# A change to a kernel

A Trainium2 kernel in Tile for eight cores. Each change is traced through the code before it is run; then its result is given, and at the end why.

## The inputs

From the reference program:

~~~python
D_MODEL = 1024
BATCH = 1
SEQ = 512
DEPTH = 1
CONV_DIM = 512
CONV_WIDTH = 31
GLA_HEADS = 4
GLA_DK = 128
GLA_DV = 256
GLA_LOWRANK = 16
GLA_TAU = 16.0
GLA_CHUNK = 64
QK_DIM = GLA_HEADS * GLA_DK
V_DIM = GLA_HEADS * GLA_DV
N_BRANCH = 2
N_GROUPS = 4
EXPERTS_PER_GROUP = 8
N_EXPERTS = N_GROUPS * EXPERTS_PER_GROUP
TOP_K = 2
D_EXPERT = 512
EPS = 1e-6
N_MOD = 6
IN_SIZES = (2 * CONV_DIM, QK_DIM, QK_DIM, V_DIM, V_DIM, GLA_LOWRANK, N_BRANCH * D_MODEL)
IN_DIM = 2 * CONV_DIM + 2 * QK_DIM + 2 * V_DIM + GLA_LOWRANK + N_BRANCH * D_MODEL
kernel_name = "hybrid_conv_gla_hmoe_adaln_block"
_drawn_inputs = setup_float32
def setup_float32(seed: int = 0) -> dict:
    key = jax.random.key(0)
    ks = jax.random.split(key, 32)
    f32 = jnp.float32
    L, D = DEPTH, D_MODEL
    def nrm(k, shape, scale):
        return jax.random.normal(k, shape, f32) * scale
    def gain(k, shape):
        return 1.0 + 0.05 * jax.random.normal(k, shape, f32)
    return {
        "x": jax.random.normal(ks[0], (BATCH, SEQ, D), f32),
        "c": jax.random.normal(ks[1], (BATCH, D), f32),
        "w_ada": nrm(ks[2], (L, D, N_MOD * D), 0.5 * D ** -0.5),
        "b_ada": nrm(ks[3], (L, N_MOD * D), 0.02),
        "g_norm1": gain(ks[4], (L, D)),
        "w_in": nrm(ks[5], (L, D, IN_DIM), D ** -0.5),
        "w_dw": nrm(ks[6], (L, CONV_WIDTH, 1, CONV_DIM), CONV_WIDTH ** -0.5),
        "b_dw": nrm(ks[7], (L, CONV_DIM), 0.02),
        "g_conv_ln": gain(ks[8], (L, CONV_DIM)),
        "b_conv_ln": nrm(ks[9], (L, CONV_DIM), 0.02),
        "w_conv_pw": nrm(ks[10], (L, CONV_DIM, D), CONV_DIM ** -0.5),
        "b_conv_pw": nrm(ks[11], (L, D), 0.02),
        "w_a2": nrm(ks[12], (L, GLA_LOWRANK, QK_DIM), GLA_LOWRANK ** -0.5),
        "b_a2": nrm(ks[13], (L, QK_DIM), 0.02),
        "g_gla_norm": gain(ks[14], (L, V_DIM)),
        "w_gla_o": nrm(ks[15], (L, V_DIM, D), V_DIM ** -0.5),
        "w_out": nrm(ks[16], (L, D, D), D ** -0.5),
        "g_norm2": gain(ks[17], (L, D)),
        "w_router_g": nrm(ks[18], (L, D, N_GROUPS), D ** -0.5),
        "b_router_g": nrm(ks[19], (L, N_GROUPS), 0.01),
        "w_router_e": nrm(ks[20], (L, D, N_EXPERTS), D ** -0.5),
        "b_router_e": nrm(ks[21], (L, N_EXPERTS), 0.01),
        "w1": nrm(ks[22], (L, N_EXPERTS, D, D_EXPERT), D ** -0.5),
        "w3": nrm(ks[23], (L, N_EXPERTS, D, D_EXPERT), D ** -0.5),
        "w2": nrm(ks[24], (L, N_EXPERTS, D_EXPERT, D), D_EXPERT ** -0.5),
        "w_ada_f": nrm(ks[25], (D, 2 * D), 0.5 * D ** -0.5),
        "b_ada_f": nrm(ks[26], (2 * D,), 0.02),
        "g_final": gain(ks[27], (D,)),
    }
def setup_float32(seed=0):
    import zlib
    import numpy as np
    out = dict(_drawn_inputs(seed))
    spreads = {}
    factors = {'b_ada': 3.148,
     'g_norm1': 4.174,
     'b_dw': 8.0,
     'g_conv_ln': 6.823,
     'b_conv_ln': 23.778,
     'b_conv_pw': 23.677,
     'b_a2': 8.0,
     'g_gla_norm': 7.477,
     'g_norm2': 3.353,
     'b_router_g': 8.0,
     'b_router_e': 31.064}
    for name, (base, spread) in spreads.items():
        noise = np.random.default_rng([zlib.crc32(name.encode()), seed]).standard_normal(out[name].shape)
        drawn = base * np.exp(spread * noise) if base else spread * noise
        out[name] = __import__('jax').numpy.asarray(drawn.astype(out[name].dtype))
    for name, factor in factors.items():
        out[name] = (out[name] * factor).astype(out[name].dtype)
    return out
def setup_inputs():
    return {k: jnp.asarray(v).astype(jnp.bfloat16) for k, v in setup_float32(0).items()}
~~~

## The kernel

This version passes the check below. Parts that the changes do not touch are left out, as marked.

~~~python
import numpy as np
import concourse.bass as bass
import concourse.tile as tile
from concourse import mybir
from concourse.replica_groups import CoreAddress, get_dma_mask_from_physical, logical_to_physical_core_id
F32, F16, BF = mybir.dt.float32, mybir.dt.float16, mybir.dt.bfloat16
AF = mybir.ActivationFunctionType
OP = mybir.AluOpType
G8 = [list(range(8))]
ALL = ("core_a", "core_b", "hbm")
D, S, CAP = 1024, 512, 64
EPS = 1e-6
def input_shard_spec():
    return {
        "c": (None, ALL),
        "w_ada": (None, ALL, None),
        "w_ada_f": (ALL, None),
        "w_dw": (None, None, None, ALL),
        "b_dw": (None, ALL),
        "g_conv_ln": (None, ALL),
        "b_conv_ln": (None, ALL),
        "w_conv_pw": (None, None, ALL),
# ... lines 23 to 30 left out
    }
def _pack(cols, dt):
    off, parts, o = {}, [], 0
    for k, v in cols.items():
        off[k] = (o, v.shape[1])
        o += v.shape[1]
        parts.append(v)
    return np.concatenate(parts, 1).astype(dt), off
def _consts():
# ... lines 40 to 52 left out
    a = {
# ... lines 54 to 63 left out
        "pos": np.tile((np.arange(64)[:, None] < np.arange(64)[None, :]) * 1.0, (2, 2)),
        "iota": np.tile(np.arange(1, CAP + 1)[None, :], (128, 1)),
# ... lines 66 to 72 left out
    def __init__(self, eng, tc):
        self._e, self._tc = eng, tc
    def __getattr__(self, n):
        f = getattr(self._e, n)
        def g(*a, **k):
            r = f(*a, **k)
            if hasattr(r, "ins"):
                self._tc.keep_in_program_order(r)
            return r
        return g
def kernel(tc: tile.TileContext, ins: dict, outs: list) -> None:
    nc = tc.nc
    V, A, T, P, SP = (Pin(e, tc) for e in (nc.vector, nc.scalar, nc.tensor, nc.gpsimd, nc.sync))
# ... lines 86 to 100 left out
    ):
        def t(shape, dt, name, tag=None, bufs=1):
            return sb.tile(shape, dt, name=name, tag=tag or name, bufs=bufs)
        def tmp(name, p=128, dt=F32):
            return sb.tile([p, 512], dt, name=name, tag="tmp", bufs=8)
        def ps(shape, dt=F32, name="p"):
            return pp.tile(shape, dt, name=name, tag="ps", bufs=8)
        loads = []
        def after(load, what):
            tc.add_manual_dep(load.ins, what.ins.name, mybir.DependencyInfo(mybir.DependencyClass.Sync, mybir.DependencyReason.DATA), reason="order of exchanges and loads")
        def ld(out_, in_, window=4):
            r_ = SP.dma_start(out=out_, in_=in_)
            if window and len(loads) >= window:
                tc.add_manual_dep(r_.ins, loads[-window].ins.name, mybir.DependencyInfo(mybir.DependencyClass.Sync, mybir.DependencyReason.DATA), reason="paced")
            if window:
                loads.append(r_)
            return r_
        modr = t([32, 512], F32, "modr")
        modr2 = t([96, 512], F32, "modr2")
        lnr = t([16, 512], F16, "lnr")
        oga = t([128, 8, 512], F16, "oga")
        ogr = [oga[:, 4 * i:4 * i + 4].rearrange("p a (b f) -> p (a b) f", b=2) for i in range(2)]
        ogf_ = oga[:].rearrange("p a f -> p (a f)").bitcast(BF)
        yr = [ogf_[:, 0:2048].rearrange("p (r f) -> p r f", r=8), ogf_[:, 2048:4096].rearrange("p (r f) -> p r f", r=8)]
        u2a = t([128, 8, 512], F16, "u2a")
        u2r = u2a[:]
        zall = u2a[:, 0:4].rearrange("p a (b f) -> p (a b) f", b=2)
        fr = [u2a[:, 4 * i:4 * i + 4].rearrange("p a (b f) -> p (a b) f", b=2).bitcast(BF) for i in range(2)]
        mTr = t([128, 8, 64], F16, "mTr")
        cbr = t([128, 8, 4], F32, "cbr")
        shared = [modr, modr2, lnr, oga, u2a, mTr, cbr]
        cA = t(list(cA_.shape), F16, "cA")
        cB = t(list(cB_.shape), F32, "cB")
        cC = t([32, 4], F32, "cC")
        kA = {k: cA[:, o:o + n] for k, (o, n) in oA.items()}
        kB = {k: cB[:, o:o + n] for k, (o, n) in oB.items()}
        ident, ones = kA["ident"], kA["ones"]
        x_sb = t([128, 4, 1024], BF, "x_sb", tag="w1_2")
        csb = t([128, 1], BF, "csb")
# ... lines 140 to 146 left out
        def table(func):
            A.activation(out=dm[:], in_=eps[0:1], func=func)
# ... lines 149 to 156 left out
        def win(c0, n):
            return w_in[0, :, bass.ds(c0, n)].rearrange("(k p) f -> p k f", p=128)
        wqk = t([128, 8, 256], BF, "wqk", tag="w2_1")
        wv = t([128, 8, 256], BF, "wv", tag="w3_1")
        wcr = t([128, 2, 8, 128], BF, "wcr")
# ... lines 162 to 172 left out
        small += [(brr[:, 0:4], ins["b_router_g"][:, :]), (brr[:, 4:36], ins["b_router_e"][:, :])]
        small += [(xo[64 * hf:64 * hf + 64, :].rearrange("p (i f) -> p i f", i=2), ins["x"][0, bass.ds(pid * 64, 64), :].rearrange("p (i h f) -> p i h f", i=2, h=2)[:, :, hf]) for hf in range(2)]
        small = iter(small)
        def little():
            for d_, s_ in [next(small, (None, None))]:
                if d_ is not None:
                    ld(d_, s_, 0)
        ld(cA[:], cAd[:], 0)
        ld(csb[:], ins["c"].rearrange("o (p f) -> (o p) f", p=128), 0)
# ... lines 182 to 188 left out
        P.dma_start(out=vt[8:9, :], in_=ins["g_gla_norm"][:, :])
        P.dma_start(out=vt[9:10, :], in_=ins["b_conv_pw"][:, :])
        for n_, k_ in enumerate(("b_dw", "g_conv_ln", "b_conv_ln")):
            P.dma_start(out=vt[10 + n_:11 + n_, :].rearrange("o (t f) -> o t f", t=2), in_=ins[k_].unsqueeze(1).to_broadcast([1, 2, 64]) if hasattr(ins[k_], "unsqueeze") else ins[k_][:, :].unsqueeze(1).to_broadcast([1, 2, 64]))
        P.dma_start(out=vt[16:32, 0:64], in_=ins["w_dw"][0, 0:31:2, 0, :])
        P.dma_start(out=vt[17:32, 64:128], in_=ins["w_dw"][0, 1:31:2, 0, :])
        cc_cm = tc.collective(replica_groups=G8, shared_outs=[x_[:] for x_ in shared], sems=18)
        cc = cc_cm.__enter__()
        sems = iter(cc.sems)
        def gather(dst, src, pat):
            s = next(sems)
            inc = cc.remote_dma_broadcast_einops(dst, src, remote_sem=s, repeat=pat)
            cc.wait_inc(s, inc, acquire=[dst])
        def a2a(dst, src, pat):
            s = next(sems)
            inc = cc.remote_dma_broadcast_einops(dst, src, remote_sem=s, rearrange=pat)
            cc.wait_inc(s, inc, acquire=[dst])
        wz = ps([128, 512], name="wz")
        def warm(n):
            for _ in range(n):
                T.matmul(wz[:], lhsT=ident, rhs=cA[:, 0:512], start=True, stop=True)
        warm(6)
        th = t([128, 1], F32, "cth")
        A.activation(out=th[:], in_=csb[:], func=AF.Tanh, scale=0.5)
        ch = t([128, 1], F32, "chalf")
        V.tensor_scalar(out=ch[:], in0=csb[:], scalar1=0.5, scalar2=None, op0=OP.mult)
        ca = t([128, 1], F32, "ca")
        V.scalar_tensor_tensor(out=ca[:], in0=th[:], scalar=1.0, in1=ch[:], op0=OP.add, op1=OP.mult)
        ca32 = t([128, 32], F16, "ca32")
        V.tensor_copy(out=ca32[:], in_=ca[:].to_broadcast([128, 32]))
        ARS = AF.Abs_reciprocal_sqrt
        def mod_partial(wt, dst, eng=None):
            pm = ps([128, 512], name="pm")
            for j in range(4):
                last = T.matmul(pm[32 * j:32 * j + 32, :], lhsT=ca32[:], rhs=wt[:, 512 * j:512 * j + 512], start=True, stop=True, tile_position=(0, 32 * j))
            if eng is V:
                V.tensor_copy(out=dst, in_=pm[:])
            else:
                A.copy(out=dst, in_=pm[:])
            return last
# ... lines 229 to 232 left out
        junk2 = t([128, 1024], F16, "junk2")
# ... lines 234 to 236 left out
        def norm(i):
            V.tensor_scalar(out=xn[:, i], in0=x_sb[:, i], scalar1=rsx[:, i:i + 1], scalar2=None, op0=OP.mult)
# ... lines 239 to 265 left out
        A.activation(out=xn[:, 1], in_=x_sb[:, 1], func=AF.Copy, scale=rsx[:, 1:2])
# ... lines 267 to 271 left out
        def transposes(i):
            for k in range(8):
                T.transpose(xT[k // 2][:, k % 2, 128 * i:128 * i + 128], xn[:, i, 128 * k:128 * k + 128], ident)
# ... lines 275 to 278 left out
        A.copy(out=vT[:], in_=pvt[:])
# ... lines 280 to 294 left out
        V.scalar_tensor_tensor(out=A1[:].rearrange("p (j i) -> p j i", j=2), in0=pv[:, 2:4, :], scalar=1.0, in1=g1s.rearrange("p (j i) -> p j i", j=2), op0=OP.add, op1=OP.mult)
        V.tensor_copy(out=sh1[:].rearrange("p (j i) -> p j i", j=2), in_=pv[:, 0:2, :])
        uT = t([128, 8, 512], F16, "uT")
# ... lines 298 to 303 left out
        V.tensor_scalar(out=lgh[:, 0:2], in0=vT[:, 11:13], scalar1=0.5, scalar2=None, op0=OP.mult)
        V.tensor_scalar(out=lgh[:, 2:3], in0=vT[:, 11:12], scalar1=-0.5, scalar2=None, op0=OP.mult)
        V.tensor_scalar(out=gh[:], in0=ggl, scalar1=0.5, scalar2=None, op0=OP.mult)
# ... lines 307 to 312 left out
        wpw = t([128, 8, 128], BF, "wpw")
        wgo = t([128, 8, 128], BF, "wgo")
# ... lines 315 to 320 left out
        def ld1(tile_, w, e):
            src = ins[w][0, e].rearrange("(k p) f -> p k f", p=128)
            k_, f_ = src.shape[1:]
            for j in range(k_):
                for c in range(0, f_, 512):
                    ld(tile_[:, j, c:c + 512], src[:, j, c:c + 512], 7)
# ... lines 327 to 335 left out
        for _ in range(2):
# ... lines 337 to 366 left out
        def projT(w, c0, name, order=range(8), mid=None):
            p_ = ps([128, 512], name=name)
            for n_, k in enumerate(order):
                T.matmul(p_[:], lhsT=w[:, k, c0:c0 + 128], rhs=uT[:, k], start=(n_ == 0), stop=(n_ == 7))
                if n_ == 3 and mid is not None:
                    mid()
            return p_
# ... lines 374 to 380 left out
        A.activation(out=a1[:], in_=pa[:], func=AF.Identity, bias=kA["e16"])
        pg = ps([128, 4, 128], name="pg")
        ls = t([128, 4, 128], F16, "ls")
        def decay_logits():
            for i in range(4):
                T.matmul(pg[:, i], lhsT=a1[:, 128 * i:128 * i + 128], rhs=wa2f[:], start=True, stop=True)
        pc = projT(wcg, 0, "pc", mid=decay_logits)
        A.activation(out=ls[:], in_=pg[:], func=AF.Softplus, scale=-1.0)
        table(AF.Exp)
        sg = tmp("sg", 64)
        A.activation(out=sg[:], in_=pc[64:128, :], func=AF.Tanh, scale=0.5)
        V.scalar_tensor_tensor(out=zp[0:64, 30:542], in0=sg[:], scalar=1.0, in1=pc[0:64, :], op0=OP.add, op1=OP.mult)
        dg = t([128, 16, 64], F16, "dg")
        P.tensor_tensor(out=dg[:], in0=kA["dident"].unsqueeze(1).to_broadcast([128, 16, 64]), in1=vT[:, 16:32].unsqueeze(2).to_broadcast([128, 16, 64]), op=OP.mult)
        P.tensor_copy(out=zp[64:128, 31:543], in_=zp[0:64, 30:542])
        pk = projT(wqk, 128, "pk")
        k16 = t([128, 3, 128], F16, "k16")
        A.copy(out=k16[:], in_=pk.rearrange("p (c i) -> p c i", c=4)[:, 0:3])
# ... lines 399 to 412 left out
        V.tensor_copy(out=bsm[:], in_=pb[:, :, 63:64])
        c2s = (slice(0, 2), slice(2, 4))
        for c2 in c2s:
# ... lines 416 to 418 left out
        A.activation(out=e1[:, 0:2], in_=bc[:, 0:2], func=AF.Exp)
        A.activation(out=e2[:, 0:2], in_=bc[:, 0:2], func=AF.Exp, scale=-1.0)
        A.activation(out=el, in_=prv[:], func=AF.Exp)
        A.activation(out=e1[:, 2:4], in_=bc[:, 2:4], func=AF.Exp)
        A.activation(out=e2[:, 2:4], in_=bc[:, 2:4], func=AF.Exp, scale=-1.0)
        A.activation(out=em[:, 0].unsqueeze(2), in_=bsm[:], func=AF.Exp)
        A.activation(out=em[:, 1].unsqueeze(2), in_=pb[:, :, 127:128], func=AF.Exp)
# ... lines 426 to 433 left out
        for c2 in c2s:
# ... lines 435 to 437 left out
        A.activation(out=zc[:], in_=pz[:], func=AF.Identity, scale=0.5, bias=bdw)
        zq = t([128, 256], BF, "zq")
        A.activation(out=zq[:], in_=zc[:], func=AF.Square)
        V.tensor_tensor(out=klt[:], in0=pkt[:], in1=el, op=OP.mult)
# ... lines 442 to 444 left out
        aT = t([128, 4, 128], F16, "aT")
        V.tensor_tensor(out=aT[:], in0=pat[:], in1=kA["mask"].unsqueeze(1).to_broadcast([128, 4, 128]), op=OP.mult)
# ... lines 447 to 454 left out
        idb = t([128, 128], BF, "idb")
        P.tensor_copy(out=idb[:], in_=ident)
        iotaM = t([128, CAP, 32], F16, "iotaM")
        P.tensor_copy(out=iotaM[:], in_=kA["iota"].unsqueeze(2).to_broadcast([128, CAP, 32]))
# ... lines 459 to 481 left out
        A.copy(out=st[:], in_=pst[:])
        V.tensor_copy(out=u0, in_=pu[:, 0])
# ... lines 484 to 487 left out
        P.tensor_tensor(out=va[:], in0=muv, in1=muv, op=OP.mult)
        P.tensor_tensor(out=va[:], in0=ex2, in1=va[:], op=OP.subtract)
        P.tensor_scalar(out=va[:], in0=va[:], scalar1=0.0, scalar2=EPS, op0=OP.max, op1=OP.add)
        V.tensor_scalar(out=ny[:].bitcast(I32), in0=va[:].bitcast(I32), scalar1=1, scalar2=None, op0=OP.logical_shift_right)
        V.tensor_scalar(out=ny[:].bitcast(I32), in0=ny[:].bitcast(I32), scalar1=-1, scalar2=0x5F3759DF, op0=OP.mult, op1=OP.add)
# ... lines 493 to 497 left out
        P.tensor_tensor(out=y8[:, 4:8], in0=muv, in1=y8[:, 0:4], op=OP.mult)
        A.activation(out=Ts[0], in_=pu[:, 0], func=AF.Copy, scale=emm[:, 1:2])
        V.scalar_tensor_tensor(out=Ss[:, 0], in0=u0, scalar=eml[:, 1:2], in1=pu[:, 1], op0=OP.mult, op1=OP.add)
        A.activation(out=Ts[1], in_=Ss[:, 0], func=AF.Copy, scale=emm[:, 2:3])
        V.scalar_tensor_tensor(out=Ss[:, 1], in0=Ss[:, 0], scalar=eml[:, 2:3], in1=pu2[:], op0=OP.mult, op1=OP.add)
        A.activation(out=Ts[2], in_=Ss[:, 1], func=AF.Copy, scale=emm[:, 3:4])
        pr = projT(wr_, 0, "pr")
        ths = tmp("ths")
        A.activation(out=ths[:], in_=pr[:], func=AF.Tanh, scale=0.5)
        sr = tmp("sr")
        V.scalar_tensor_tensor(out=sr[:], in0=ths[:], scalar=1.0, in1=pr[:], op0=OP.add, op1=OP.mult)
        po = [ps([128, 4, 128], name=f"po{h_}") for h_ in range(2)]
        plm = ps([128, 2, 256], name="plm")
        def po_half(h_):
            hs_ = slice(128 * h_, 128 * h_ + 128)
            for i in range(4):
                if h_ == 1 and i == 2:
                    ln_rows()
                T.matmul(po[h_][:, i], lhsT=v[:, i, hs_], rhs=aT[:, i], start=True, stop=(i == 0))
                if i > 0:
                    T.matmul(po[h_][:, i], lhsT=Ts[i - 1][:, hs_], rhs=qe[:, i], start=False, stop=True)
        def ln_rows():
            for si in range(2):
                for i in range(4):
                    th_ = i // 2
                    T.matmul(plm[64 * th_:64 * th_ + 64, si, 128 * (i % 2):128 * (i % 2) + 128], lhsT=ident[0:8, 4 * si + i:4 * si + i + 1].to_broadcast([8, 64]), rhs=yT[:], start=True, stop=True, tile_position=(0, 64 * th_))
# ... lines 524 to 529 left out
        V.tensor_copy(out=mhl[0:12, :], in_=pvs[0:12, :])
        V.tensor_tensor(out=mhl[32:44, :], in0=pvs[0:12, :], in1=mhl[0:12, :], op=OP.subtract)
# ... lines 532 to 534 left out
        A.copy(out=yT[:], in_=pyT[:])
# ... lines 536 to 539 left out
        A.activation(out=o2[:, 0], in_=po[0].rearrange("p c i -> p (c i)"), func=AF.Square)
        table(ARS)
        A.activation(out=o2[:, 1], in_=po[1].rearrange("p c i -> p (c i)"), func=AF.Square)
        zn = t([128, 256], F16, "zn")
        zb = t([128, 256], F16, "zb")
        V.scalar_tensor_tensor(out=ogf[:], in0=po[0].rearrange("p c i -> p (c i)"), scalar=gh[:], in1=sr[:], op0=OP.mult, op1=OP.mult)
        V.scalar_tensor_tensor(out=zn[:], in0=zc[:], scalar=lgh[:, 0:1], in1=plm[:, 0], op0=OP.mult, op1=OP.mult)
        V.scalar_tensor_tensor(out=zn[:], in0=plm[:, 1], scalar=lgh[:, 2:3], in1=zn[:], op0=OP.mult, op1=OP.add)
# ... lines 548 to 558 left out
        V.tensor_scalar(out=zb[:], in0=zn[:], scalar1=lgh[:, 1:2], scalar2=None, op0=OP.add)
        tz = t([128, 256], F16, "tz")
        A.activation(out=tz[:], in_=zn[:], func=AF.Tanh, bias=lgh[:, 1:2])
# ... lines 562 to 576 left out
        vnames = ["ga1", "sh2", "sc2", "ga2", "shf", "scf"]
        def mod_vec(n, gain=False, late=False):
            vi = vnames.index(n)
            def rows(dst, lhs, rhs):
                for i in range(2):
                    for hf in range(2):
                        T.matmul(dst[64 * hf:64 * hf + 64, 256 * i:256 * i + 256], lhsT=lhs(i), rhs=rhs[:, 256 * hf:256 * hf + 256], start=True, stop=True, tile_position=(0, 64 * hf))
# ... lines 584 to 689 left out
        mx = t([128, 8], F32, "mx")
        V.max(out=mx[:], in_=lemf)
        w2nd = t([128, 1], F32, "w2nd")
        A.activation(out=w2nd[:], in_=mx[:, 0:1], func=AF.Exp, scale=-1.0, bias=mx[:, 1:2])
# ... lines 694 to 698 left out
        em2 = t([128, 32], F32, "em2")
        after(expert_loads[46], V.scalar_tensor_tensor(out=em2[:], in0=top[:, 1], scalar=w2nd[:], in1=top[:, 0], op0=OP.mult, op1=OP.max, accum_out=den[:]))
        comb = t([128, 32], F32, "comb")
        V.reciprocal(out=den[:], in_=den[:])
        V.tensor_scalar(out=comb[:], in0=em2[:], scalar1=den[:], scalar2=gm[:, 3:4], op0=OP.mult, op1=OP.mult)
        a2a(cbr[:], comb[:].rearrange("p (s e) -> p s e", s=8), "R p S e -> S p R e")
        for hf in range(2):
            A.copy(out=g2s[:, hf], in_=pg2[hf][:])
        for f_, _ in evac:
            f_()
        hh = t([128, 2, 512], BF, "hh", tag="qe")
        P.tensor_copy(out=hh[:, 0], in_=h[:])
        P.tensor_tensor(out=hh[:, 1], in0=h[:], in1=hh[:, 0], op=OP.subtract)
        cbf = cbr[:].rearrange("p r e -> p (r e)")
        mk = t([128, 32], F16, "mk")
        V.tensor_scalar(out=mk[:], in0=cbf, scalar1=0.0, scalar2=None, op0=OP.is_gt)
        ppos = ps([128, 32], name="ppos")
        T.matmul(ppos[:], lhsT=kA["pos"][0:64, :], rhs=mk[0:64, :], start=True, stop=False)
        for r in range(1, 8):
            T.matmul(ppos[:, 4 * r:32], lhsT=ones[0:64, :], rhs=mk[0:64, 0:32 - 4 * r], start=False, stop=(r == 7))
        posm = t([128, 32], F16, "posm")
        V.scalar_tensor_tensor(out=posm[:], in0=ppos[:], scalar=1.0, in1=mk[:], op0=OP.add, op1=OP.mult)
        Pm = t([128, CAP, 32], F16, "Pm", tag="uT")
        for rg in (slice(0, 8), slice(8, 16), slice(16, 24), slice(24, 32)):
            V.tensor_tensor(out=Pm[:, :, rg], in0=iotaM[:, :, rg], in1=posm[:, rg].unsqueeze(1).to_broadcast([128, CAP, 8]), op=OP.is_equal)
        c16r = t([128, 32], F16, "c16r")
        V.tensor_copy(out=c16r[:], in_=cbf)
        Pw = t([128, 32, CAP], F16, "Pw", tag="iotaM")
        Pr = Pm[:].rearrange("p s (r e) -> p r e s", r=8)
        pcn = ps([1, 32], name="pcn")
        T.matmul(pcn[:], lhsT=ones[0:64, 0:1], rhs=mk[0:64, :], start=True, stop=True)
        evac[1][1]()
        cn4 = t([1, 4], F32, "cn4")
        cni = t([1, 5], mybir.dt.int32, "cni")
        V.tensor_reduce(out=cn4[:], in_=pcn[:].rearrange("p (r e) -> p e r", r=8), axis=mybir.AxisListType.X, op=OP.add)
        V.tensor_reduce(out=cni[:, 4:5], in_=cn4[:], axis=mybir.AxisListType.X, op=OP.max)
        V.tensor_copy(out=cni[:, 0:4], in_=cn4[:])
        P.tensor_tensor(out=Pw[:], in0=Pm[:].rearrange("p s c -> p c s"), in1=c16r[:].unsqueeze(2).to_broadcast([128, 32, CAP]), op=OP.mult)
        Pwr = Pw[:].rearrange("p (r q j) s -> p r q (j s)", r=8, q=2)
        xg = t([128, 8, 256], F16, "xg", tag="wcr")
        kcol = lambda hf, q: 4 * (q // 2) + 2 * hf + q % 2
        for q in range(4):
            px = [ps([128, 256], name=f"px{hf}") for hf in range(2)]
            for r in range(8):
                for hf in range(2):
                    T.matmul(px[hf][:], lhsT=u2r[64 * hf:64 * hf + 64, r, 128 * q:128 * q + 128], rhs=Pr[64 * hf:64 * hf + 64, r], start=(r == 0), stop=(r == 7), tile_position=(64 * hf, 0))
            V.tensor_copy(out=xg[:, kcol(0, q)], in_=px[0][:])
            A.copy(out=xg[:, kcol(1, q)], in_=px[1][:])
        hid = t([128, 4, 4, 64], F16, "hid", tag="v")
        ye = t([128, 2, 2, 512], BF, "ye")
        PT = t([128, 2, 8, 64], F16, "PT", tag="dg")
        def up(e):
            ph = ps([128, 2, 4, 64], name="ph")
            for a_, wt in ((0, w1t[e]), (1, w3t[e])):
                for f in range(4):
                    for k in (0, 2, 1, 3, 4, 6, 5, 7):
                        T.matmul(ph[:, a_, f], lhsT=wt[:, k, 128 * f:128 * f + 128], rhs=xg[:, k, 64 * e:64 * e + 64], start=(k == 0), stop=(k == 7))
            tt = tmp("tt")[:, 0:256].rearrange("p (f s) -> p f s", f=4)
            sl = tmp("sl")[:, 0:256].rearrange("p (f s) -> p f s", f=4)
            A.activation(out=tt, in_=ph[:, 0], func=AF.Tanh, scale=0.5)
            V.scalar_tensor_tensor(out=sl, in0=tt, scalar=1.0, in1=ph[:, 0], op0=OP.add, op1=OP.mult)
            V.scalar_tensor_tensor(out=hid[:, e], in0=sl, scalar=0.5, in1=ph[:, 1], op0=OP.mult, op1=OP.mult)
        def overflow():
            with tc.If(most > CAP):
                inside = V.memset(ypx[:], 0.0)
                after(inside, last_down)
                with tc.For_i(0, 4, 1) as e:
                    mine = nc.values_load(cni[0:1, bass.ds(e, 1)], min_val=0, max_val=512)
                    with tc.If(mine > CAP):
                        for w_, n_ in ((w1t[0], "w1"), (w3t[0], "w3"), (w2t[0], "w2")):
                            src = ins[n_][0, bass.ds(e, 1)].rearrange("o (k p) f -> p (o k) f", p=128)
                            k_ = src.shape[1]
                            for j in range(0, k_, k_ // 4):
                                SP.dma_start(out=w_[:, j:j + k_ // 4], in_=src[:, j:j + k_ // 4])
                        pe8 = tmp("pe8")[:, 0:8].unsqueeze(2)
                        ce8 = tmp("ce8")[:, 0:8].unsqueeze(2)
                        V.tensor_copy(out=pe8, in_=posm[:].rearrange("p (r e) -> p r e", r=8)[:, :, bass.ds(e, 1)])
                        V.tensor_copy(out=ce8, in_=c16r[:].rearrange("p (r e) -> p r e", r=8)[:, :, bass.ds(e, 1)])
                        with tc.For_i(CAP, mine, CAP):
                            one_pass(pe8, ce8)
            return inside
        def one_pass(pe8, ce8):
            V.tensor_scalar(out=pe8, in0=pe8, scalar1=float(-CAP), scalar2=None, op0=OP.add)
            banks = [ps([128, 512], name=f"ob{i}") for i in range(3)]
            turn = [0]
            def bank(p, dt=F32):
                turn[0] += 1
                bk = banks[turn[0] % 3]
                return (bk[:] if dt is F32 else bk[:].bitcast(dt))[0:p]
# ... lines 788 to 801 left out
            V.tensor_copy(out=xe, in_=pxt)
            pho = [bank(64) for i in range(2)]
            for i, wt in enumerate((w1t[0], w3t[0])):
                for k in range(8):
                    T.matmul(pho[i], lhsT=xe[:, k], rhs=wt[:, k, :], start=(k == 0), stop=(k == 7))
            tt, sl = tmp("tto", 64), tmp("slo", 64)
            A.activation(out=tt[:], in_=pho[0], func=AF.Tanh, scale=0.5)
            V.scalar_tensor_tensor(out=sl[:], in0=tt[:], scalar=1.0, in1=pho[0], op0=OP.add, op1=OP.mult)
            hs_ = tt[:].bitcast(F16)[:, 0:512]
            V.scalar_tensor_tensor(out=hs_, in0=sl[:], scalar=0.5, in1=pho[1], op0=OP.mult, op1=OP.mult)
            pht = bank(128, F16)[:, 0:256].rearrange("p (k s) -> p k s", k=4)
            for f in range(4):
                T.transpose(pht[:, f], hs_[:, 128 * f:128 * f + 128], ident[0:64, 0:64])
            hT = xe[:, 0:4]
            V.tensor_copy(out=hT, in_=pht)
            yo = xs.bitcast(BF).rearrange("p h f -> p (h f)")
            for hf in range(2):
                pyo = bank(64)
                for f in range(4):
                    T.matmul(pyo, lhsT=hT[:, f], rhs=w2t[0][:, f, 512 * hf:512 * hf + 512], start=(f == 0), stop=(f == 3))
                V.tensor_tensor(out=yo[:, 512 * hf:512 * hf + 512], in0=pyo, in1=g2s[0:64, hf], op=OP.mult)
            pwt = bank(64, F16)[:, 0:512].rearrange("p (k s) -> p k s", k=8)
            for r in range(8):
                T.transpose(pwt[:, r], ow[0:64, r], ident[0:64, 0:64])
            wT = oh[0:64]
            V.tensor_copy(out=wT, in_=pwt)
            for r in range(8):
                pso = bank(128)
                for hf in range(2):
                    T.matmul(pso[64 * hf:64 * hf + 64], lhsT=wT[:, r], rhs=yo.rearrange("p (c h f) -> p c h f", c=2, h=2)[:, :, hf], start=True, stop=True, tile_position=(0, 64 * hf))
                V.tensor_tensor(out=ypx[:, r], in0=ypx[:, r], in1=pso, op=OP.add)
        cols = (slice(0, 256), slice(256, 512))
        def down(q, c):
            pe_ = ps([128, 512], name="pye")
            for f in range(4):
                for j in range(2):
                    e = 2 * q + j
                    r_ = T.matmul(pe_[64 * j:64 * j + 64], lhsT=hid[:, e, f], rhs=w2t[e][:, f, 512 * c:512 * c + 512], start=(f == 0), stop=(f == 3), tile_position=(0, 64 * j))
            V.tensor_tensor(out=ye[:, q, c], in0=pe_[:], in1=g2s[:, c], op=OP.mult)
            return r_
        up(0)
        most = nc.values_load(cni[:, 4:5], min_val=0, max_val=512)
        up(1)
        up(2)
        ppt = [ps([128, 2, 4, 64], F16, name=f"ppt{i}") for i in range(2)]
        for q in range(2):
            for r in range(8):
                p0 = 64 * (r % 2)
                T.transpose(ppt[r % 2][:, q, r // 2], Pwr[p0:p0 + 64, r, q], ident[p0:p0 + 64, p0:p0 + 64], tile_position=(p0, 0))
        for i in range(2):
            (V.tensor_copy, A.copy)[i](out=PT[:, :, i::2], in_=ppt[i][:])
        up(3)
        down(0, 0)
        down(0, 1)
        last_down = down(1, 0)
        h2 = t([128, 512], F32, "h2", tag="ke")
        yall = t([128, 4096], BF, "yall", tag="uT")
        ypt = [yall[:, 2048 * c:2048 * c + 2048].rearrange("p (r f) -> p r f", r=8) for c in range(2)]
        ypx = t([128, 8, 512], BF, "ypx", tag="w1_1")
        P.memset(ypx[:, 0, 0:1], 0.0)
        inside = overflow()
        def scatter(dst, c, s_, qs=(0, 1)):
            for q in qs:
                for hf in range(2):
                    r_ = T.matmul(dst[64 * hf:64 * hf + 64], lhsT=PT[:, q, s_], rhs=ye[:, q, c, 256 * hf:256 * hf + 256], start=(q == 0), stop=(q == 1), tile_position=(0, 64 * hf))
            return r_
        for c in range(2):
            ahead = [ps([128, 256], name="pys") for _ in range(4)]
            for s_ in range(4):
                scatter(ahead[s_], c, s_, (0,))
            for s_ in range(8):
                if s_ == 4 and c == 0:
                    down(1, 1)
                py_ = ahead[s_] if s_ < 4 else ps([128, 256], name="pys")
                scatter(py_, c, s_, (1,) if s_ < 4 else (0, 1))
                (A.copy, V.tensor_copy)[s_ % 2 == 0](out=ypt[c][:, s_], in_=py_[:])
            with tc.If(most > CAP):
                V.tensor_tensor(out=ypt[c], in0=ypt[c], in1=ypx[:, :, cols[c]], op=OP.add)
            a2a(yr[c], ypt[c], "R p S f -> S p R f")
        sqf = t([128, 2], F32, "sqf")
        prf = ps([128, 1], name="prf")
        pyts = [ps([128, 512], name=f"pyt{c2}")[:, 0:cols[c2].stop - cols[c2].start] for c2 in range(2)]
        for c2, cs in enumerate(cols):
            for i in range(2):
                T.matmul(pyts[c2], lhsT=idb[:], rhs=hh[:, i, cs], start=(i == 0), stop=False)
        table(ARS)
        for c2, cs in enumerate(cols):
            pyt = pyts[c2]
            for r in range(8):
                T.matmul(pyt, lhsT=idb[:], rhs=yr[c2][:, r], start=False, stop=(r == 7))
            A.activation(out=junk2[:, cs], in_=pyt, func=AF.Square, accum_out=sqf[:, c2:c2 + 1])
            V.tensor_tensor(out=h2[:, cs], in0=pyt, in1=vecs["scf"][:, cs], op=OP.mult)
        for c2 in range(2):
            T.matmul(prf[:], lhsT=kB["pair"], rhs=sqf[:, c2:c2 + 1], start=(c2 == 0), stop=(c2 == 1))
        rsf = t([128, 1], F32, "rsf")
        A.activation(out=rsf[:], in_=prf[:], func=ARS, scale=1.0 / D, bias=eps[:])
        fins = []
        for c2 in range(2):
            cs = slice(256 * c2, 256 * c2 + 256)
            fin = fr[c2][:, 0]
            V.scalar_tensor_tensor(out=fin, in0=h2[:, cs], scalar=rsf[:], in1=vecs["shf"][:, cs], op0=OP.mult, op1=OP.add)
            fins.append(fin)
        fsem = [next(sems) for _ in range(4)]
        for arm in tc.SwitchCoreId([mybir.EngineType.Pool], n=128):
            me = arm.logical % 8
            phys = [logical_to_physical_core_id(arm.logical - me + r, arm.node_id_4) for r in range(8)]
            root = CoreAddress.from_physical(phys[0])
            masks = [get_dma_mask_from_physical(phys[r], phys[0]) for r in range(1, 8)]
            for n_ in range(4):
                c2, hp = n_ // 2, slice(64 * (n_ % 2), 64 * (n_ % 2) + 64)
                if me:
                    cc.remote_dma(fr[c2][hp, me], fins[c2][hp], remote_sem=fsem[n_], pid=root.pnc, routing_id=root.rid, dma_engine_mask=masks[me - 1])
                else:
                    cc.wait_inc(fsem[n_], sum(bin(m_).count("1") for m_ in masks), acquire=[fr[c2][hp, 1:8]])
        o3 = out[0].rearrange("(r p) f -> p r f", p=64)
        for c2, r0 in ((0, 0), (0, 1), (1, 0)):
# ... lines 918 to 922 left out
~~~

## The check

Each version is built for the chip and then run in the instruction-level simulator with its race detector on. The run must end, and the outputs must be finite and agree with the reference within bounds. A version can fail by a data race, a semaphore race, a deadlock, NaN or inf, wrong values, a read of memory that it has not written, or a refusal by the build. The simulator fills memory that was never written with NaN and refuses most reads of bytes that still belong to an earlier tile. Tile gives a tile its slot at its first write; tiles of one tag take their slots in the order in which the code first writes them, while other ready work may be reordered; a deadlock over slots is found when the kernel is built.

## Change 1, to the kernel above

~~~diff
--- before.py
+++ after.py
@@ -121,14 +121,16 @@
         oga = t([128, 8, 512], F16, "oga")
         ogr = [oga[:, 4 * i:4 * i + 4].rearrange("p a (b f) -> p (a b) f", b=2) for i in range(2)]
         ogf_ = oga[:].rearrange("p a f -> p (a f)").bitcast(BF)
-        yr = [ogf_[:, 0:2048].rearrange("p (r f) -> p r f", r=8), ogf_[:, 2048:4096].rearrange("p (r f) -> p r f", r=8)]
+        yr = [ogf_[:, 1024 * c:1024 * c + 1024].rearrange("p (r f) -> p r f", r=8) for c in range(2)]
+        yr2 = ogf_[:, 2048:4096].rearrange("p (r f) -> p r f", r=8)
         u2a = t([128, 8, 512], F16, "u2a")
         u2r = u2a[:]
         zall = u2a[:, 0:4].rearrange("p a (b f) -> p (a b) f", b=2)
         fr = [u2a[:, 4 * i:4 * i + 4].rearrange("p a (b f) -> p (a b) f", b=2).bitcast(BF) for i in range(2)]
         mTr = t([128, 8, 64], F16, "mTr")
         cbr = t([128, 8, 4], F32, "cbr")
-        shared = [modr, modr2, lnr, oga, u2a, mTr, cbr]
+        flr = t([1, 8, 4], F32, "flr")
+        shared = [flr, modr, modr2, lnr, oga, u2a, mTr, cbr]
         cA = t(list(cA_.shape), F16, "cA")
         cB = t(list(cB_.shape), F32, "cB")
         cC = t([32, 4], F32, "cC")
@@ -192,7 +194,7 @@
             P.dma_start(out=vt[10 + n_:11 + n_, :].rearrange("o (t f) -> o t f", t=2), in_=ins[k_].unsqueeze(1).to_broadcast([1, 2, 64]) if hasattr(ins[k_], "unsqueeze") else ins[k_][:, :].unsqueeze(1).to_broadcast([1, 2, 64]))
         P.dma_start(out=vt[16:32, 0:64], in_=ins["w_dw"][0, 0:31:2, 0, :])
         P.dma_start(out=vt[17:32, 64:128], in_=ins["w_dw"][0, 1:31:2, 0, :])
-        cc_cm = tc.collective(replica_groups=G8, shared_outs=[x_[:] for x_ in shared], sems=18)
+        cc_cm = tc.collective(replica_groups=G8, shared_outs=[x_[:] for x_ in shared], sems=20)
         cc = cc_cm.__enter__()
         sems = iter(cc.sems)
         def gather(dst, src, pat):
@@ -706,6 +708,17 @@
             A.copy(out=g2s[:, hf], in_=pg2[hf][:])
         for f_, _ in evac:
             f_()
+        anyo = t([64, 8], F16, "anyo")
+        ano = t([64, 8], F32, "ano")
+        V.tensor_reduce(out=ano[:], in_=comb[0:64].rearrange("p (s e) -> p s e", s=8), axis=mybir.AxisListType.X, op=OP.max)
+        V.tensor_scalar(out=anyo[:], in0=ano[:], scalar1=0.0, scalar2=None, op0=OP.is_gt)
+        pco = ps([64, 16], name="pco")
+        T.matmul(pco[:, 0:8], lhsT=kA["pos"][0:64, 0:64], rhs=anyo[:], start=True, stop=True)
+        T.matmul(pco[0:1, 8:16], lhsT=ones[0:64, 0:1], rhs=anyo[:], start=True, stop=True)
+        cpo = t([64, 8], F16, "cpo")
+        V.scalar_tensor_tensor(out=cpo[:], in0=pco[:, 0:8], scalar=1.0, in1=anyo[:], op0=OP.add, op1=OP.mult)
+        co = t([64, 8, 64], F16, "co", tag="aT")
+        V.tensor_tensor(out=co[:, :, 0:32], in0=kA["iota"][0:64, 0:32].unsqueeze(1).to_broadcast([64, 8, 32]), in1=cpo[:].unsqueeze(2).to_broadcast([64, 8, 32]), op=OP.is_equal)
         hh = t([128, 2, 512], BF, "hh", tag="qe")
         P.tensor_copy(out=hh[:, 0], in_=h[:])
         P.tensor_tensor(out=hh[:, 1], in0=h[:], in1=hh[:, 0], op=OP.subtract)
@@ -716,6 +729,14 @@
         T.matmul(ppos[:], lhsT=kA["pos"][0:64, :], rhs=mk[0:64, :], start=True, stop=False)
         for r in range(1, 8):
             T.matmul(ppos[:, 4 * r:32], lhsT=ones[0:64, :], rhs=mk[0:64, 0:32 - 4 * r], start=False, stop=(r == 7))
+        pcn = ps([1, 32], name="pcn")
+        T.matmul(pcn[:], lhsT=ones[0:64, 0:1], rhs=mk[0:64, :], start=True, stop=True)
+        pot = ps([128, 8, 64], name="pot")
+        for r in range(8):
+            for cq in range(4):
+                T.matmul(pot[32 * cq:32 * cq + 32, r], lhsT=co[:, r, 0:32], rhs=ident[0:64, 0:64], start=True, stop=True, tile_position=(0, 32 * cq))
+        ohT = t([128, 8, 64], F16, "ohT", tag="wgo")
+        A.copy(out=ohT[:], in_=pot[:])
         posm = t([128, 32], F16, "posm")
         V.scalar_tensor_tensor(out=posm[:], in0=ppos[:], scalar=1.0, in1=mk[:], op0=OP.add, op1=OP.mult)
         Pm = t([128, CAP, 32], F16, "Pm", tag="uT")
@@ -725,14 +746,18 @@
         V.tensor_copy(out=c16r[:], in_=cbf)
         Pw = t([128, 32, CAP], F16, "Pw", tag="iotaM")
         Pr = Pm[:].rearrange("p s (r e) -> p r e s", r=8)
-        pcn = ps([1, 32], name="pcn")
-        T.matmul(pcn[:], lhsT=ones[0:64, 0:1], rhs=mk[0:64, :], start=True, stop=True)
         evac[1][1]()
         cn4 = t([1, 4], F32, "cn4")
         cni = t([1, 5], mybir.dt.int32, "cni")
         V.tensor_reduce(out=cn4[:], in_=pcn[:].rearrange("p (r e) -> p e r", r=8), axis=mybir.AxisListType.X, op=OP.add)
         V.tensor_reduce(out=cni[:, 4:5], in_=cn4[:], axis=mybir.AxisListType.X, op=OP.max)
         V.tensor_copy(out=cni[:, 0:4], in_=cn4[:])
+        anyr = t([128, 8], F16, "anyr")
+        V.tensor_reduce(out=anyr[:], in_=mk[:].rearrange("p (r e) -> p r e", r=8), axis=mybir.AxisListType.X, op=OP.max)
+        fl = t([1, 4], F32, "fl")
+        V.memset(fl[:], 0.0)
+        V.tensor_reduce(out=fl[:, 0:1], in_=pco[0:1, 8:16], axis=mybir.AxisListType.X, op=OP.max)
+        gather(flr[:], fl[:], "R p f -> S p R f")
         P.tensor_tensor(out=Pw[:], in0=Pm[:].rearrange("p s c -> p c s"), in1=c16r[:].unsqueeze(2).to_broadcast([128, 32, CAP]), op=OP.mult)
         Pwr = Pw[:].rearrange("p (r q j) s -> p r q (j s)", r=8, q=2)
         xg = t([128, 8, 256], F16, "xg", tag="wcr")
@@ -746,7 +771,7 @@
             A.copy(out=xg[:, kcol(1, q)], in_=px[1][:])
         hid = t([128, 4, 4, 64], F16, "hid", tag="v")
         ye = t([128, 2, 2, 512], BF, "ye")
-        PT = t([128, 2, 8, 64], F16, "PT", tag="dg")
+        PT = t([128, 2, 8, 32], F16, "PT", tag="dg")
         def up(e):
             ph = ps([128, 2, 4, 64], name="ph")
             for a_, wt in ((0, w1t[e]), (1, w3t[e])):
@@ -820,16 +845,21 @@
                 for f in range(4):
                     T.matmul(pyo, lhsT=hT[:, f], rhs=w2t[0][:, f, 512 * hf:512 * hf + 512], start=(f == 0), stop=(f == 3))
                 V.tensor_tensor(out=yo[:, 512 * hf:512 * hf + 512], in0=pyo, in1=g2s[0:64, hf], op=OP.mult)
-            pwt = bank(64, F16)[:, 0:512].rearrange("p (k s) -> p k s", k=8)
-            for r in range(8):
-                T.transpose(pwt[:, r], ow[0:64, r], ident[0:64, 0:64])
-            wT = oh[0:64]
-            V.tensor_copy(out=wT, in_=pwt)
-            for r in range(8):
-                pso = bank(128)
-                for hf in range(2):
-                    T.matmul(pso[64 * hf:64 * hf + 64], lhsT=wT[:, r], rhs=yo.rearrange("p (c h f) -> p c h f", c=2, h=2)[:, :, hf], start=True, stop=True, tile_position=(0, 64 * hf))
-                V.tensor_tensor(out=ypx[:, r], in0=ypx[:, r], in1=pso, op=OP.add)
+            wT = oh[0:64].rearrange("p r s -> p (r s)")[:, 0:256].rearrange("p (r s) -> p r s", r=8)
+            cx = tmp("cx", 64, F16)[:, 0:256].rearrange("p (r s) -> p r s", r=8)
+            with tc.For_i(0, 2, 1) as ip:
+                V.tensor_copy(out=cx.unsqueeze(1), in_=C[0:64, bass.ds(ip, 1)])
+                pwt = bank(64)[:, 0:256].rearrange("p (r s) -> p r s", r=8)
+                for r in range(8):
+                    T.matmul(pwt[:, r], lhsT=ow[0:64, r], rhs=cx[:, r], start=True, stop=True)
+                V.tensor_copy(out=wT, in_=pwt)
+                yoq = yo.rearrange("p (c q f) -> p q c f", c=2, q=4)
+                for r in range(8):
+                    pso = bank(128)[:, 0:256].rearrange("p (c f) -> p c f", c=2)
+                    for cq in range(4):
+                        T.matmul(pso[32 * cq:32 * cq + 32], lhsT=wT[:, r], rhs=yoq[:, cq], start=True, stop=True, tile_position=(0, 32 * cq))
+                    yx = ypx[:, bass.ds(ip, 1), r]
+                    V.tensor_tensor(out=yx, in0=yx, in1=pso.rearrange("p c f -> p (c f)").unsqueeze(1), op=OP.add)
         cols = (slice(0, 256), slice(256, 512))
         def down(q, c):
             pe_ = ps([128, 512], name="pye")
@@ -842,12 +872,22 @@
         up(0)
         most = nc.values_load(cni[:, 4:5], min_val=0, max_val=512)
         up(1)
+        pairs = None
+        pcp = ps([128, 8], name="pcp")
+        T.matmul(pcp[:], lhsT=kA["pos"][0:64, :], rhs=anyr[0:64, :], start=True, stop=True)
+        cpos = t([128, 8], F16, "cpos")
+        V.scalar_tensor_tensor(out=cpos[:], in0=pcp[:], scalar=1.0, in1=anyr[:], op0=OP.add, op1=OP.mult)
+        C = t([128, 2, 8, 32], F16, "C", tag="wpw")
+        V.tensor_tensor(out=C[:], in0=kA["iota"].rearrange("p (i c) -> p i c", i=2).unsqueeze(2).to_broadcast([128, 2, 8, 32]), in1=cpos[:].unsqueeze(1).unsqueeze(3).to_broadcast([128, 2, 8, 32]), op=OP.is_equal)
+        cnp = t([1, 1], mybir.dt.int32, "cnp")
+        V.tensor_reduce(out=cnp[:], in_=flr[:].rearrange("p r f -> p (r f)"), axis=mybir.AxisListType.X, op=OP.max)
+        pairs = nc.values_load(cnp[:, 0:1], min_val=0, max_val=64)
         up(2)
-        ppt = [ps([128, 2, 4, 64], F16, name=f"ppt{i}") for i in range(2)]
+        ppt = [ps([128, 2, 4, 32], name=f"ppt{i}") for i in range(2)]
         for q in range(2):
             for r in range(8):
                 p0 = 64 * (r % 2)
-                T.transpose(ppt[r % 2][:, q, r // 2], Pwr[p0:p0 + 64, r, q], ident[p0:p0 + 64, p0:p0 + 64], tile_position=(p0, 0))
+                T.matmul(ppt[r % 2][:, q, r // 2], lhsT=Pwr[p0:p0 + 64, r, q], rhs=C[p0:p0 + 64, 0, r], start=True, stop=True, tile_position=(p0, 0))
         for i in range(2):
             (V.tensor_copy, A.copy)[i](out=PT[:, :, i::2], in_=ppt[i][:])
         up(3)
@@ -855,44 +895,86 @@
         down(0, 1)
         last_down = down(1, 0)
         h2 = t([128, 512], F32, "h2", tag="ke")
-        yall = t([128, 4096], BF, "yall", tag="uT")
-        ypt = [yall[:, 2048 * c:2048 * c + 2048].rearrange("p (r f) -> p r f", r=8) for c in range(2)]
-        ypx = t([128, 8, 512], BF, "ypx", tag="w1_1")
-        P.memset(ypx[:, 0, 0:1], 0.0)
+        yall = t([128, 2048], BF, "yall", tag="uT")
+        ypt = [yall[:, 1024 * c:1024 * c + 1024].rearrange("p (r f) -> p r f", r=8) for c in range(2)]
+        ypx = t([128, 2, 8, 256], BF, "ypx", tag="w1_1")
+        P.memset(ypx[:, 0, 0, 0:1], 0.0)
         inside = overflow()
         def scatter(dst, c, s_, qs=(0, 1)):
             for q in qs:
-                for hf in range(2):
-                    r_ = T.matmul(dst[64 * hf:64 * hf + 64], lhsT=PT[:, q, s_], rhs=ye[:, q, c, 256 * hf:256 * hf + 256], start=(q == 0), stop=(q == 1), tile_position=(0, 64 * hf))
-            return r_
+                for cq in range(4):
+                    T.matmul(dst[32 * cq:32 * cq + 32], lhsT=PT[:, q, s_], rhs=ye[:, q, c, 128 * cq:128 * cq + 128], start=(q == 0), stop=(q == 1), tile_position=(0, 32 * cq))
         for c in range(2):
-            ahead = [ps([128, 256], name="pys") for _ in range(4)]
+            ahead = [ps([128, 128], name="pys") for _ in range(4)]
             for s_ in range(4):
                 scatter(ahead[s_], c, s_, (0,))
             for s_ in range(8):
                 if s_ == 4 and c == 0:
                     down(1, 1)
-                py_ = ahead[s_] if s_ < 4 else ps([128, 256], name="pys")
+                py_ = ahead[s_] if s_ < 4 else ps([128, 128], name="pys")
                 scatter(py_, c, s_, (1,) if s_ < 4 else (0, 1))
                 (A.copy, V.tensor_copy)[s_ % 2 == 0](out=ypt[c][:, s_], in_=py_[:])
             with tc.If(most > CAP):
-                V.tensor_tensor(out=ypt[c], in0=ypt[c], in1=ypx[:, :, cols[c]], op=OP.add)
+                V.tensor_tensor(out=ypt[c], in0=ypt[c], in1=ypx[:, 0, :, 128 * c:128 * c + 128], op=OP.add)
             a2a(yr[c], ypt[c], "R p S f -> S p R f")
-        sqf = t([128, 2], F32, "sqf")
+        ypt2 = t([128, 8, 256], BF, "ypt2", tag="wcr")
+        P.memset(ypt2[:, 0, 0:1], 0.0)
+        with tc.If(pairs > 32):
+            b2 = [ps([128, 512], name=f"b2{i}") for i in range(3)]
+            with tc.For_i(0, 8, 1) as r:
+                pwx = tmp("pwx", 64, F16)[:, 0:256].rearrange("p (e s) -> p e s", e=4)
+                cx = tmp("cx2", 64, F16)[:, 0:32]
+                V.tensor_copy(out=pwx, in_=Pw[0:64].rearrange("p (r e) s -> p r e s", r=8)[:, bass.ds(r, 1)].rearrange("p r e s -> p (r e) s"))
+                V.tensor_copy(out=cx.unsqueeze(1), in_=C[0:64, 1, bass.ds(r, 1)])
+                for q in range(2):
+                    T.matmul(b2[0][:, 32 * q:32 * q + 32], lhsT=pwx[:, 2 * q:2 * q + 2], rhs=cx, start=True, stop=True)
+                px2 = tmp("px2", dt=F16)[:, 0:64]
+                V.tensor_copy(out=px2, in_=b2[0][:, 0:64])
+                yp2 = b2[1][:, 0:256].rearrange("p (c f) -> p c f", c=2)
+                for q in range(2):
+                    for cq in range(4):
+                        T.matmul(yp2[32 * cq:32 * cq + 32], lhsT=px2[:, 32 * q:32 * q + 32], rhs=ye[:, q, :, 128 * cq:128 * cq + 128], start=(q == 0), stop=(q == 1), tile_position=(0, 32 * cq))
+                V.tensor_copy(out=ypt2[:, bass.ds(r, 1)], in_=b2[1][:, 0:256].unsqueeze(1))
+            with tc.If(most > CAP):
+                V.tensor_tensor(out=ypt2[:], in0=ypt2[:], in1=ypx[:, 1], op=OP.add)
+            a2a(yr2, ypt2[:], "R p S f -> S p R f")
+            V.tensor_tensor(out=co[:, :, 32:64], in0=kA["iota"][0:64, 32:64].unsqueeze(1).to_broadcast([64, 8, 32]), in1=cpo[:].unsqueeze(2).to_broadcast([64, 8, 32]), op=OP.is_equal)
+            sum2 = tmp("sum2")
+            V.memset(sum2[:], 0.0)
+            with tc.For_i(0, 8, 1) as r:
+                cx = tmp("cx3", 64, F16)[:, 0:128].rearrange("p (q s) -> p q s", q=4)
+                V.tensor_copy(out=cx, in_=co[:, bass.ds(r, 1), 32:64].to_broadcast([64, 4, 32]))
+                T.matmul(b2[0][:, 0:64], lhsT=cx.rearrange("p q s -> p (q s)"), rhs=ident[0:64, 0:64], start=True, stop=True)
+                o2_ = tmp("o2_", dt=F16)[:, 0:64]
+                V.tensor_copy(out=o2_, in_=b2[0][:, 0:64])
+                y2_ = tmp("y2_", dt=BF)[:, 0:256]
+                V.tensor_copy(out=y2_.unsqueeze(1), in_=yr2[:, bass.ds(r, 1)])
+                for cq in range(4):
+                    hf, b = cq // 2, cq % 2
+                    T.matmul(b2[1 + b][64 * hf:64 * hf + 64, 0:256], lhsT=o2_[32 * cq:32 * cq + 32], rhs=y2_[32 * cq:32 * cq + 32], start=True, stop=True, tile_position=(32 * cq, 64 * hf))
+                for b in range(2):
+                    s2_ = sum2[:].rearrange("p (c b f) -> p c b f", c=2, b=2)[:, :, b]
+                    V.tensor_tensor(out=s2_, in0=s2_, in1=b2[1 + b][:, 0:256].rearrange("p (c f) -> p c f", c=2), op=OP.add)
+            V.tensor_tensor(out=hh[:, 1], in0=hh[:, 1], in1=sum2[:], op=OP.add)
+        sqf = t([128, 4], F32, "sqf")
         prf = ps([128, 1], name="prf")
-        pyts = [ps([128, 512], name=f"pyt{c2}")[:, 0:cols[c2].stop - cols[c2].start] for c2 in range(2)]
-        for c2, cs in enumerate(cols):
-            for i in range(2):
-                T.matmul(pyts[c2], lhsT=idb[:], rhs=hh[:, i, cs], start=(i == 0), stop=False)
+        pyts = [[ps([128, 512], name=f"pyt{c2}{b}")[:, 0:128] for b in range(2)] for c2 in range(2)]
+        part = lambda c2, b: slice(256 * c2 + 128 * b, 256 * c2 + 128 * b + 128)
+        for c2 in range(2):
+            for b in range(2):
+                for i in range(2):
+                    T.matmul(pyts[c2][b], lhsT=idb[:], rhs=hh[:, i, part(c2, b)], start=(i == 0), stop=False)
         table(ARS)
-        for c2, cs in enumerate(cols):
-            pyt = pyts[c2]
+        for c2 in range(2):
             for r in range(8):
-                T.matmul(pyt, lhsT=idb[:], rhs=yr[c2][:, r], start=False, stop=(r == 7))
-            A.activation(out=junk2[:, cs], in_=pyt, func=AF.Square, accum_out=sqf[:, c2:c2 + 1])
-            V.tensor_tensor(out=h2[:, cs], in0=pyt, in1=vecs["scf"][:, cs], op=OP.mult)
-        for c2 in range(2):
-            T.matmul(prf[:], lhsT=kB["pair"], rhs=sqf[:, c2:c2 + 1], start=(c2 == 0), stop=(c2 == 1))
+                for cq in range(4):
+                    hf, b = cq // 2, cq % 2
+                    T.matmul(pyts[c2][b][64 * hf:64 * hf + 64], lhsT=ohT[32 * cq:32 * cq + 32, r], rhs=yr[c2][32 * cq:32 * cq + 32, r], start=False, stop=(r == 7), tile_position=(32 * cq, 64 * hf))
+            for b in range(2):
+                A.activation(out=junk2[:, part(c2, b)], in_=pyts[c2][b], func=AF.Square, accum_out=sqf[:, 2 * c2 + b:2 * c2 + b + 1])
+                V.tensor_tensor(out=h2[:, part(c2, b)], in0=pyts[c2][b], in1=vecs["scf"][:, part(c2, b)], op=OP.mult)
+        for n_ in range(4):
+            T.matmul(prf[:], lhsT=kB["pair"], rhs=sqf[:, n_:n_ + 1], start=(n_ == 0), stop=(n_ == 3))
         rsf = t([128, 1], F32, "rsf")
         A.activation(out=rsf[:], in_=prf[:], func=ARS, scale=1.0 / D, bias=eps[:])
         fins = []
~~~

### Trace

1. Hunks in order.
 - `yr` becomes two [128, 8, 128] views at 0:1024 and 1024:2048 of `ogf_`. `yr2` takes 2048:4096. `flr` [1,8,4] F32 is a new shared output.
 - `sems` goes from 18 to 20.
 - `anyo`, `ano`, `pco`, `cpo`, `co` (tag aT) are built on the token side.
 - `pcn` moves up; `pot` (one bank) and `ohT` (tag wgo) are added.
 - `anyr`, `fl` and a gather into `flr` are added.
 - `PT` shrinks to 32 slots per source.
 - `one_pass` gets a loop over `ip`.
 - `pcp`, `cpos`, `C` (tag wpw), `cnp` and `pairs` are added; `ppt` comes from matmuls against `C`.
 - `yall` halves, `ypx` is reshaped, and `scatter` uses four column tiles.
 - A block `If(pairs > 32)` with `ypt2`, `b2` and a third exchange is added.
 - The final sum uses four banks and row tiles.

2. Shared buffers and semaphores. Two `next(sems)` calls are new: `gather(flr...)` and `a2a(yr2...)`. 18 + 2 = 20, so the iterator suffices. Could a peer write `yr2` while `ogr[1]` is still being read here? A peer sends it after receiving this core's `comb` and `fl`, which depend on the norm after the output projection that consumes `oga`. The first `yr` exchange relies on the same data chain, and `yr2` comes later still.

3. Do both sides number tokens alike? The token side computes `ano` = max over e of `comb[p, s, e]`, then `anyo`, then the exclusive count through `pos[0:64, 0:64]`; `cpo = (count + 1) * anyo`. The expert side takes `mk = cbf > 0`, `anyr` = max over e for source r, and the same `pos`. `comb` and `cbr` are both F32, so the signs agree. For tokens 3, 7, 9 both give 1, 2, 3. The ranks coincide, and F16 holds 0..64 exactly.

4. `pco` holds two groups in one bank: [0:64, 0:8] and [0:1, 8:16], both `start=True`. The second clears written bits in quadrant 0. Does that harm the first? The Trainium skill's PSUM page says `first_mm` clears bits, not data, and nothing accumulates here afterwards. Both reads are by V after both matmuls.

5. `pot`: lhsT `co[:, r, 0:32]` is [64,32], rhs identity [64,64], output 32 partitions at 32*cq, column tile (0, 32*cq). The columns are 8*64 = 512 F32, exactly one bank. r=0, cq=0 gives `pot[c, 0, p] = co[p, 0, c]`; r=7, cq=3 gives rows 96..127, columns 448..511. `co` columns 32:64 are unwritten at this point, but no read outside the conditional touches them. `co` is 8*64*2 = 1024 B, equal to `aT`; `ohT` is 1024 B in a 2048 B slot.

6. Can PSUM slots lock up now that `pco`, `pcn` and `pot` are live together? V reaches `posm` and frees `ppos` without needing `pot`. `pcn` and `pco` are freed by V's later reductions, and no printed V instruction up to those waits for `pot`. `evac` is defined in lines left out, so its bank holdings cannot be counted; the printed lines show no cycle.

7. `fl` is memset over all four columns, then column 0 is reduced, so `flr` arrives fully written: 8 sources times 4 floats. `cnp` is a max over 32 values, identical on all eight cores. Hence `pairs > 32` is taken by all or by none, and the exchange inside it cannot be one-sided. Each core issues its `flr` send before V needs the result, so no mutual wait forms.

8. `C`: iota viewed as [128,2,1,32] against `cpos` as [128,1,8,1]; each operand has three free dimensions. C[p,0,r,c] is 1 when c+1 equals the rank and C[p,1,r,c] when c+33 does. The size is 2*8*32*2 = 1024 B in `wpw`'s 2048 B.

9. `ppt`: lhsT `Pwr[p0:p0+64, r, q]` is [64,128], rhs [64,32]. Row tile 0 (even r) goes to `ppt[0]`, row tile 64 (odd r) to `ppt[1]`, so row tiles keep separate banks. `PT[64j+s, q, r, c]` = weight of slot s of expert 2q+j for compact slot c. r=0, r=4 and r=7 land at ppt[0] index 0, ppt[0] index 2 and ppt[1] index 3. `PT[:, :, i::2]` restores them.

10. `scatter`: for cq, output rows 32cq..32cq+31, `ye` columns 128cq..128cq+127, q=0 starts and q=1 adds. Each cq is its own quadrant, so one quadrant's start leaves the other three quadrants' bits alone. Result: row 32cq+c, feature 512c' + 128cq + f for column half c'. The exchange shapes [128,8,128] match `yr[c]`.

11. Final sum. `pyts[c2][b]` is opened by `idb` over all 128 partitions and gets `start=False` afterwards. For cq=0,1,2,3: (hf,b) = (0,0),(0,1),(1,0),(1,1). Feature 512c2 + 256hf + 128b + f goes to row 64hf+p, column 256c2+128b+f, which is the layout of `h` from the `xo` load. Values agree. `sqf` has four columns, all written, and all summed into `prf`.

12. Do row tiles collide there? cq=0 (rows 0..31) and cq=2 (rows 64..95) both write bank `pyts[c2][0]`, the first to quadrants 0 and 1, the second to quadrants 2 and 3. The skill's PSUM page quotes the vendor that different row tiles may not use one bank at once, but its measured error is for one bank and one quadrant. Within a quadrant only one 32-row tile writes: quadrants 0-1 of bank b see row 32b, quadrants 2-3 row 64+32b. The split by b removes the measured conflict; the vendor's wider wording stays a residue of risk. The opening `idb` matmuls occupy all rows, and the skill has matmuls start and complete in order.

13. `If(pairs > 32)`. 64 tokens per core over four groups give about 16 per group, hence fewer per half group; the block is probably skipped at run time but must build. `ypt2` is 4096 B, as `xg` is, and gets its slot through `P.memset` before the block. `b2` is first written in a loop: three banks, while the pending `pys` drain. `yr2`, `Pw`, `C` and `cpo` are still live under their names. The row tiles there go to `b2[1 + b]`, separated as in step 12.

14. `one_pass`: `cx` takes a `tmp` slot after `sl` and `tt` had their last use. `ypx[:, ds(ip,1), r]` is [128,1,256], matching `pso` flattened. Lines 788 to 801 are left out. The total of `ypx` is unchanged at 8192 B.

15. Weighing: numbering, layouts, slots, semaphores and banks agree on the printed lines. The riskiest new access is the row-tiled accumulation into `pyts`, closed by `hf, b = cq // 2, cq % 2`, which gives each bank and quadrant a single row tile. The forecast is a pass, with a bank conflict as the leading alternative and a build refusal in the conditional block behind it.

Verdict before the run: it passes the check (chance of passing: 68 in 100).

### Result

The version passed the check.

## Why change 1 passed

A near version failed with a data race:

~~~text
concourse.bass_interp.WorkerRaceCondition: Worker process crashed during simulation: 2 (exit code 1), 4 (exit code 1), 5 (exit code 1), 7 (exit code 1), 8 (exit code 1)
[cut]
~~~

From that version to this one:

~~~diff
--- before.py
+++ after.py
@@ -921,5 +921,5 @@
         P.memset(ypt2[:, 0, 0:1], 0.0)
         with tc.If(pairs > 32):
-            b2 = [ps([128, 512], name=f"b2{i}") for i in range(2)]
+            b2 = [ps([128, 512], name=f"b2{i}") for i in range(3)]
             with tc.For_i(0, 8, 1) as r:
                 pwx = tmp("pwx", 64, F16)[:, 0:256].rearrange("p (e s) -> p e s", e=4)
@@ -950,26 +950,30 @@
                 y2_ = tmp("y2_", dt=BF)[:, 0:256]
                 V.tensor_copy(out=y2_.unsqueeze(1), in_=yr2[:, bass.ds(r, 1)])
-                s2_ = b2[1][:].rearrange("p (c h f) -> p h c f", c=2, h=2)
                 for cq in range(4):
-                    T.matmul(s2_[64 * (cq // 2):64 * (cq // 2) + 64, cq % 2], lhsT=o2_[32 * cq:32 * cq + 32], rhs=y2_[32 * cq:32 * cq + 32].rearrange("p (c f) -> p c f", c=2), start=True, stop=True, tile_position=(32 * cq, 64 * (cq // 2)))
-                V.tensor_tensor(out=sum2[:], in0=sum2[:], in1=b2[1][:], op=OP.add)
+                    hf, b = cq // 2, cq % 2
+                    T.matmul(b2[1 + b][64 * hf:64 * hf + 64, 0:256], lhsT=o2_[32 * cq:32 * cq + 32], rhs=y2_[32 * cq:32 * cq + 32], start=True, stop=True, tile_position=(32 * cq, 64 * hf))
+                for b in range(2):
+                    s2_ = sum2[:].rearrange("p (c b f) -> p c b f", c=2, b=2)[:, :, b]
+                    V.tensor_tensor(out=s2_, in0=s2_, in1=b2[1 + b][:, 0:256].rearrange("p (c f) -> p c f", c=2), op=OP.add)
             V.tensor_tensor(out=hh[:, 1], in0=hh[:, 1], in1=sum2[:], op=OP.add)
-        sqf = t([128, 2], F32, "sqf")
+        sqf = t([128, 4], F32, "sqf")
         prf = ps([128, 1], name="prf")
-        pyts = [ps([128, 512], name=f"pyt{c2}")[:, 0:cols[c2].stop - cols[c2].start] for c2 in range(2)]
-        for c2, cs in enumerate(cols):
-            for i in range(2):
-                T.matmul(pyts[c2], lhsT=idb[:], rhs=hh[:, i, cs], start=(i == 0), stop=False)
+        pyts = [[ps([128, 512], name=f"pyt{c2}{b}")[:, 0:128] for b in range(2)] for c2 in range(2)]
+        part = lambda c2, b: slice(256 * c2 + 128 * b, 256 * c2 + 128 * b + 128)
+        for c2 in range(2):
+            for b in range(2):
+                for i in range(2):
+                    T.matmul(pyts[c2][b], lhsT=idb[:], rhs=hh[:, i, part(c2, b)], start=(i == 0), stop=False)
         table(ARS)
-        for c2, cs in enumerate(cols):
-            pyt = pyts[c2]
+        for c2 in range(2):
             for r in range(8):
                 for cq in range(4):
-                    hf, f0 = cq // 2, 128 * (cq % 2)
-                    T.matmul(pyt[64 * hf:64 * hf + 64, f0:f0 + 128], lhsT=ohT[32 * cq:32 * cq + 32, r], rhs=yr[c2][32 * cq:32 * cq + 32, r], start=False, stop=(r == 7 and cq % 2 == 1), tile_position=(32 * cq, 64 * hf))
-            A.activation(out=junk2[:, cs], in_=pyt, func=AF.Square, accum_out=sqf[:, c2:c2 + 1])
-            V.tensor_tensor(out=h2[:, cs], in0=pyt, in1=vecs["scf"][:, cs], op=OP.mult)
-        for c2 in range(2):
-            T.matmul(prf[:], lhsT=kB["pair"], rhs=sqf[:, c2:c2 + 1], start=(c2 == 0), stop=(c2 == 1))
+                    hf, b = cq // 2, cq % 2
+                    T.matmul(pyts[c2][b][64 * hf:64 * hf + 64], lhsT=ohT[32 * cq:32 * cq + 32, r], rhs=yr[c2][32 * cq:32 * cq + 32, r], start=False, stop=(r == 7), tile_position=(32 * cq, 64 * hf))
+            for b in range(2):
+                A.activation(out=junk2[:, part(c2, b)], in_=pyts[c2][b], func=AF.Square, accum_out=sqf[:, 2 * c2 + b:2 * c2 + b + 1])
+                V.tensor_tensor(out=h2[:, part(c2, b)], in0=pyts[c2][b], in1=vecs["scf"][:, part(c2, b)], op=OP.mult)
+        for n_ in range(4):
+            T.matmul(prf[:], lhsT=kB["pair"], rhs=sqf[:, n_:n_ + 1], start=(n_ == 0), stop=(n_ == 3))
         rsf = t([128, 1], F32, "rsf")
         A.activation(out=rsf[:], in_=prf[:], func=ARS, scale=1.0 / D, bias=eps[:])
~~~

The weakest place is the closing sum, where four 32-row tiles of `ohT` and `yr[c2]` write PSUM. What keeps it right is `hf, b = cq // 2, cq % 2` with the destination `pyts[c2][b][64 * hf:64 * hf + 64]`. Rows 0 and 64 share bank b=0, rows 32 and 96 share bank b=1. Inside a bank, hf=0 writes quadrants 0-1 and hf=1 writes quadrants 2-3, so each bank and quadrant is written by one 32-row tile only.

The near version held both column halves in one bank: `pyt[64 * hf:64 * hf + 64, f0:f0 + 128]`. There cq=0 and cq=1, rows 0 and 32, wrote quadrants 0-1 of one bank at different columns, and cq=2 and cq=3 did so in quadrants 2-3. Its conditional block did the same in `b2[1]`; with three tiles the halves go to `b2[1 + b]`.

The rule is from the Trainium skill's PSUM page: two TensorE writes from different row tiles of one tiling mode into one bank and quadrant collide, and the page guards PSUM by bank and quadrant, not by address. The message says only `WorkerRaceCondition` in five workers and names no pair. The lines that differ part the row tiles in both places and otherwise only follow that split. Which of the two places raised the race is not shown; `pyts` is the likelier, since that loop is unconditional and `b2` is reached only if `pairs > 32`.

On a chip. No chip run of this version is shown, and a pass in the simulator leaves that open.

The trace in hindsight. The forecast was right. Step 12 decided it: it found the row tiles that share a bank and showed that quadrants separate them; step 13 carried this to `b2[1 + b]`. Recounted: `pot` 8*64 = 512 F32, `ypt2` 8*256*2 = 4096 B, `ypx` 2*8*256*2 = 8192 B, semaphores 18 + 2 = 20.

The pass settles for the simulator the doubt of step 12 about two row tiles in different quadrants of one bank, and the build doubt of step 13. Steps 2 and 6 rested partly on left-out lines, the reads of `ogr` and the definition of `evac`. That the `pairs > 32` block is skipped was an estimate in step 13.

To carry over. When a matmul is split into row tiles by `tile_position`, list for every PSUM bank and 32-partition quadrant which row tiles write it; disjoint columns do not separate two row tiles; another bank does, and in this simulator run another quadrant did.
